# A change to a kernel

A Trainium2 kernel in Tile. Each change is traced through the code before it is run; then its result is given, and at the end why.

## The inputs

From the reference program:

~~~python
D_MODEL = 2048
BATCH = 1
SEQ = 256
DEPTH = 2
CHUNK = 64
Q_BLOCK = 128
D_MIX = D_MODEL
D_ATT = D_MIX // 2
D_SSM = D_MIX - D_ATT
N_HEADS = 8
HEAD_DV = D_ATT // N_HEADS
HEAD_DK = HEAD_DV // 2
SSM_GROUP = 16
N_GROUPS = D_SSM // SSM_GROUP
STATE = 64
N_BUCKETS = 32
MAX_DISTANCE = 128
EPS = 1e-6
NEG_INF = -1e30
D_IN = 4 * D_ATT + 2 * D_SSM
kernel_name = "hybrid_diffattn_s5_parallel_heads"
_drawn_inputs = setup_inputs
def setup_inputs(seed: int = 0) -> dict:
    key = jax.random.key(seed)
    ks = jax.random.split(key, 20)
    f32 = jnp.float32
    nrm = lambda k, shape, s: jax.random.normal(k, shape, f32) * s
    x = jax.random.normal(ks[0], (BATCH, SEQ, D_MODEL), f32)
    rel_bias = nrm(ks[1], (N_BUCKETS, N_HEADS), 0.1)
    pre_norm_g = 1.0 + nrm(ks[2], (DEPTH, D_MODEL), 0.02)
    post_norm_g = 1.0 + nrm(ks[3], (DEPTH, D_MODEL), 0.02)
    w_in = nrm(ks[4], (DEPTH, D_MODEL, D_IN), D_MODEL ** -0.5)
    lambda_q1 = nrm(ks[5], (DEPTH, HEAD_DK), 0.1)
    lambda_k1 = nrm(ks[6], (DEPTH, HEAD_DK), 0.1)
    lambda_q2 = nrm(ks[7], (DEPTH, HEAD_DK), 0.1)
    lambda_k2 = nrm(ks[8], (DEPTH, HEAD_DK), 0.1)
    subln_g = 1.0 + nrm(ks[9], (DEPTH, HEAD_DV), 0.02)
    ssm_a_re = -0.5 + nrm(ks[10], (DEPTH, N_GROUPS, STATE), 0.01)
    ssm_a_im = (math.pi * jnp.arange(STATE, dtype=f32))[None, None, :] + nrm(ks[11], (DEPTH, N_GROUPS, STATE), 0.01)
    ssm_log_dt = jax.random.uniform(ks[12], (DEPTH, N_GROUPS), f32, math.log(1e-3), math.log(1e-1))
    ssm_b_re = nrm(ks[13], (DEPTH, N_GROUPS, STATE, SSM_GROUP), (2 * SSM_GROUP) ** -0.5)
    ssm_b_im = nrm(ks[14], (DEPTH, N_GROUPS, STATE, SSM_GROUP), (2 * SSM_GROUP) ** -0.5)
    ssm_c_re = nrm(ks[15], (DEPTH, N_GROUPS, SSM_GROUP, STATE), (2 * STATE) ** -0.5)
    ssm_c_im = nrm(ks[16], (DEPTH, N_GROUPS, SSM_GROUP, STATE), (2 * STATE) ** -0.5)
    ssm_d = nrm(ks[17], (DEPTH, D_SSM), 1.0)
    w_glu = nrm(ks[18], (DEPTH, D_SSM, 2 * D_SSM), D_SSM ** -0.5)
    w_out = nrm(ks[19], (DEPTH, D_MIX, D_MODEL), D_MIX ** -0.5)
    return {"x": x, "rel_bias": rel_bias, "pre_norm_g": pre_norm_g, "post_norm_g": post_norm_g,
            "w_in": w_in, "lambda_q1": lambda_q1, "lambda_k1": lambda_k1,
            "lambda_q2": lambda_q2, "lambda_k2": lambda_k2, "subln_g": subln_g,
            "ssm_a_re": ssm_a_re, "ssm_a_im": ssm_a_im, "ssm_log_dt": ssm_log_dt,
            "ssm_b_re": ssm_b_re, "ssm_b_im": ssm_b_im, "ssm_c_re": ssm_c_re,
            "ssm_c_im": ssm_c_im, "ssm_d": ssm_d, "w_glu": w_glu, "w_out": w_out}
def setup_inputs(seed=0):
    import zlib
    import numpy as np
    out = dict(_drawn_inputs(seed))
    spreads = {}
    factors = {'subln_g': 2.802,
     'ssm_a_re': 8.0,
     'ssm_b_re': 3.039,
     'ssm_b_im': 3.097,
     'ssm_c_re': 3.063,
     'ssm_c_im': 3.01}
    for name, (base, spread) in spreads.items():
        noise = np.random.default_rng([zlib.crc32(name.encode()), seed]).standard_normal(out[name].shape)
        drawn = base * np.exp(spread * noise) if base else spread * noise
        out[name] = __import__('jax').numpy.asarray(drawn.astype(out[name].dtype))
    for name, factor in factors.items():
        out[name] = (out[name] * factor).astype(out[name].dtype)
    return out
~~~

## The kernel

This version passes the check below. Parts that the changes do not touch are left out, as marked.

~~~python
import math
from collections import deque
from contextlib import ExitStack
import concourse.bass as bass
import concourse.tile as tile
from concourse import mybir
from concourse._compat import with_exitstack
from concourse.masks import make_identity
F32 = mybir.dt.float32
F32R = mybir.dt.float32r
I32 = mybir.dt.int32
AF = mybir.ActivationFunctionType
ALU = mybir.AluOpType
AX = mybir.AxisListType
DEPTH = 2
D = 2048
HEADS = 8
NPAIR = 32
EPS = 1e-6
NK = 3.0 / 16.0
DK = math.sqrt(D)
NEG = -1e30
MAGIC = 12582912.0
SC = 70
# ... lines 25 to 27 left out
TB = 38
PG = 1
CAP = 1500.0
RES = 0.0
SA = 51
SD = 2
SB = (75, 65)
SE = (2, 2)
PB = (80, 79)
PD = (1, 1)
F0 = 7
EB = 400
W3 = 4
WB = 1
LT = 6
LB = 2
SX = 144
NA = 2
TPS = ([(0, 1024), (1024, 1024)], [(0, 512), (512, 768), (1280, 768)])
WY = 2
UB = 1500
YS = (3, 3)
GELU_C = math.sqrt(2.0 / math.pi)
BUCKET_STARTS = [0, 1, 2, 3, 4, 5, 6, 7, 8, 12, 16, 23, 32, 46, 64, 91]
COL = {"q": 0, "k": 1024, "v": 2048, "za": 3072, "u": 4096, "zs": 5120}
@with_exitstack
def hybrid_trunk(ctx: ExitStack, tc, x, rel_bias, pre_norm_g, post_norm_g, w_in, lambda_q1, lambda_k1,
# ... lines 55 to 57 left out
    V, A, P, G, SY = nc.vector, nc.scalar, nc.tensor, nc.gpsimd, nc.sync
    cp = ctx.enter_context(tc.tile_pool(name="cp", bufs=1))
    rp = ctx.enter_context(tc.tile_pool(name="rp", bufs=1))
    wp = ctx.enter_context(tc.tile_pool(name="wp", bufs=5))
    sp = ctx.enter_context(tc.tile_pool(name="sp", bufs=3))
    tp = ctx.enter_context(tc.tile_pool(name="tp", bufs=3))
    t5 = ctx.enter_context(tc.tile_pool(name="t5", bufs=2))
    ty = ctx.enter_context(tc.tile_pool(name="ty", bufs=1))
    scp = ctx.enter_context(tc.tile_pool(name="sc", bufs=1))
    st = ctx.enter_context(tc.tile_pool(name="st", bufs=2))
    pa = ctx.enter_context(tc.tile_pool(name="pa", bufs=4, space=bass.MemoryType.PSUM))
    pb = ctx.enter_context(tc.tile_pool(name="pb", bufs=4, space=bass.MemoryType.PSUM))
    dp = ctx.enter_context(tc.tile_pool(name="dp", bufs=1, space=bass.MemoryType.DRAM))
    def R(i, name, dt=F32):
        return rp.tile([128, 2048], dt, tag=f"r{i}", name=name)
    def side(name):
        return pb.tile([128, 512], F32, tag="side", name=name)
    def acc(name):
        return pa.tile([128, 512], F32, tag="acc", name=name)
    def tmp(name):
        return tp.tile([128, 256], F32, tag="tmp", name=name)
    def tmp5(name):
        return t5.tile([128, 512], F32, tag="tmp5", name=name)
    load = [0.0]
    pload = [0.0]
    def tpose(o, i, idn):
        P.transpose(o, i, idn)
        pload[0] += 0.85 * i.shape[0]
    def cost(o):
        n = 1
        for d in o.shape[1:]:
            n *= d
        load[0] += 68 + n / 0.96
        return 68 + n / 0.96
    def mm4(o, l, r, start, stop):
        n, m = r.shape[-1], l.shape[-1]
        pload[0] += max(4 * n, 512) / 2.4 / (128 // max(m, 32)) * (1.0 if m > 64 else 1.7)
        mm(o, l, r, start, stop)
    def mm(o, l, r, start, stop):
        P.matmul(o, lhsT=l, rhs=r, start=start, stop=stop, skip_group_check=True)
    def tt(o, a, b, op):
        V.tensor_tensor(o, a, b, op=op)
        return cost(o)
    def mul(o, a, b):
        return tt(o, a, b, ALU.mult)
    def stt(o, a, s, b, op0, op1):
        V.scalar_tensor_tensor(out=o, in0=a, scalar=s, in1=b, op0=op0, op1=op1)
        return cost(o)
    def ts(o, a, s1, s2, op0, op1=None):
        if op1 is None:
            V.tensor_scalar(o, a, s1, None, op0=op0)
        else:
            V.tensor_scalar(o, a, s1, s2, op0=op0, op1=op1)
        return cost(o)
    def act(o, i, f, **kw):
        A.activation(out=o, in_=i, func=f, **kw)
    ident = cp.tile([128, 128], F32, name="ident")
    ones = cp.tile([128, 128], F32, name="ones")
    eye16 = cp.tile([128, 16], F32, name="eye16")
    bias = cp.tile([128, HEADS, 256], F32, name="bias")
    prm = cp.tile([128, 50], F32, name="prm")
    apow = cp.tile([128, 2, 64, 4], F32, name="apow")
    a4s = cp.tile([128, 2, 64], F32, name="a4s")
    cf = cp.tile([128, 2, 64], F32, name="cf")
    nlam = cp.tile([128, 2], F32, name="nlam")
    rbc = cp.tile([128, 256], F32, name="rbc")
    rst = cp.tile([128, 2, 2], F32, name="rst")
    ssx = cp.tile([128, 2, 5], F32, name="ssx")
    sso = cp.tile([128, 2, 5], F32, name="sso")
    t0t = cp.tile([128, 8, 64], F32, name="t0t")
    kt = cp.tile([128, 4, 2, 64], F32, name="kt")
    tabs = dp.tile([128, 3072], F32, name="tabs")
    tab = dp.tile([8, 384], F32, name="tab")
    uds = dp.tile([128, 2048], F32, name="uds")
    xsave = dp.tile([256, D], F32, name="xsave")
# ... lines 133 to 139 left out
    for l in range(DEPTH):
        chunks += [(l, "U4", n) for n in range(4)] + [(l, "u", b) for b in range(4, 8)]
        for seg in ("q", "k"):
            chunks += [(l, seg, b) for b in range(8)]
        for n in range(2):
            for seg in ("v", "za"):
                chunks += [(l, seg, 4 * n + j) for j in range(4)]
        for seg, n in (("zs", 8), ("glu", 8), ("out", 16)):
            chunks += [(l, seg, b) for b in range(n)]
    NCH = len(chunks)
    LAYER = NCH // DEPTH
    raw = {}
    split = {}
    def emit_dma(hs):
        if hs >= 2 * NCH:
            return
        l, seg, b = chunks[hs // 2]
        h = hs % 2
        t = wp.tile([128, 1024], F32, tag="raw", name="raw")
        raw[hs] = t
        if seg in ("u", "q", "k"):
            c0 = COL[seg] + 128 * b
            src = w_in_v[l][:, 8 * h:8 * h + 8, c0:c0 + 128]
        elif seg == "glu":
            k0, c0 = 4 * (b % 2) + 2 * h, 1024 * (1 - b // 2 % 2) + 512 * (b // 4)
            src = w_glu_v[l][:, k0:k0 + 2, c0:c0 + 512]
        elif seg == "U4":
            src = w_in_v[l][:, 4 * b + 2 * h:4 * b + 2 * h + 2, COL["u"]:COL["u"] + 512]
        elif seg == "out":
            k0, c0 = 4 * (b % 4) + 2 * h, 512 * (b // 4)
            src = w_out_v[l][:, k0:k0 + 2, c0:c0 + 512]
        else:
            k0, c0 = 4 * (b % 4) + 2 * h, COL[seg] + 512 * (b // 4)
            src = w_in_v[l][:, k0:k0 + 2, c0:c0 + 512]
        tv = t.rearrange("p (k c) -> p k c", k=src.shape[1])
        if hs == 0:
            for kk in range(2):
                SY.dma_start(out=tv[:, kk], in_=src[:, kk])
        else:
            SY.dma_start(out=tv, in_=src)
    weave = deque()
    late = {}
    urgent = deque()
    def fill(budget, force=False):
        while (budget > 0 and weave) or (urgent and (force or budget > 0)):
            if urgent:
# ... lines 186 to 195 left out
    def emit_hi(hs, halves=False):
# ... lines 197 to 202 left out
        elif hs == 2 * LAYER - LB:
            hold = rp.tile([128, 2048], F32R, tag="U", name="hold")
            hi = hold[:, 0:1024]
            late[hs] = hold[:, 1024:2048]
        else:
            hi = sp.tile([128, 1024], F32R, tag="hi", name="hi")
        for p in range(1 + halves):
            c = slice(512 * p, 512 * p + 512) if halves else slice(0, 1024)
            act(hi[:, c], raw[hs][:, c], AF.Copy)
        split[hs] = (hi, None)
    def emit_lo(hs, budget, halves=False):
# ... lines 214 to 216 left out
        lo = late[hs] if hs in late else sp.tile([128, 1024], F32R, tag="lo", name="lo")
        hf = hi.bitcast(F32)
        if (weave and budget > 0) or urgent:
            budget = UB if urgent else budget
            fill(budget / 3)
            for p in range(2):
                c = slice(512 * p, 512 * p + 512)
                tt(lo[:, c], src[:, c], hf[:, c], ALU.subtract)
                fill(budget / 3)
        elif halves:
            for p in range(2):
                c = slice(512 * p, 512 * p + 512)
                tt(lo[:, c], src[:, c], hf[:, c], ALU.subtract)
        else:
            tt(lo, src, hf, ALU.subtract)
        split[hs] = (hi, lo)
    def newton_ops(o, v, n, i=0):
        y = st.tile([128, n], F32, tag=f"nwy{n}{i}", name="nwy")
        h = st.tile([128, n], F32, tag=f"nwh{n}{i}", name="nwh")
        yield ts(y.bitcast(I32), v.bitcast(I32), -0.5, float(0x5F380000), ALU.mult, ALU.add)
        yield mul(h, y, y)
        yield mul(h, h, v)
        yield stt(h, h, -10.0 / 3.0, h, ALU.add, ALU.mult)
        yield ts(v, v, 9.0 / 64.0, None, ALU.mult)
        yield stt(y, h, 5.0, y, ALU.add, ALU.mult)
        yield mul(h, y, y)
        yield mul(h, h, v)
        yield stt(o, h, -3.0, y, ALU.add, ALU.mult)
    def newton(o, v, n):
        for _ in newton_ops(o, v, n):
            pass
    S = {}
    gens = []
    starts = {}
    def at(hs, g):
        starts.setdefault(hs, []).append(g)
    waiting = {}
    def advance(g):
        waiting.pop(g, None)
        try:
            r = next(g)
            if r:
                waiting[g] = r
        except StopIteration:
            gens.remove(g)
    def run_first(hs):
        gens.extend(starts.pop(hs, []))
        for g in list(gens):
            if g not in waiting:
                advance(g)
    def run_second():
        room = 4
        again = True
        while again:
            again = False
            for g in list(gens):
                if waiting.get(g, 9) <= room:
                    room -= waiting[g]
                    advance(g)
                    again = True
    def until(key):
        while key not in S:
            yield
# ... lines 280 to 293 left out
    def params_gen():
# ... lines 295 to 309 left out
        def T(nm):
            names.setdefault(nm, len(names))
            return w[:, names[nm]]
        act(T("ar"), ps[:, 0:64], AF.Copy)
        act(T("ai"), ps[:, 64:128], AF.Copy)
        act(T("ld"), ps[:, 128:192], AF.Copy)
        act(bt[0:8, 1024:1344], ps[0:8, 192:512], AF.Copy)
        act(bt[0:8, 1344:1408], ps2[0:8, 0:64], AF.Copy)
        act(prm[:, 32:50], ps2[:, 64:82], AF.Copy)
        weave.append(params_ops(T, bt))
        SY.dma_start(out=tab, in_=bt[0:8, 1024:1408])
# ... lines 321 to 335 left out
    def both(*gs):
        gs = list(gs)
        while gs:
            for g in list(gs):
                try:
                    yield next(g)
                except StopIteration:
                    gs.remove(g)
    def params_ops(T, bt):
# ... lines 345 to 360 left out
        def trig_ops():
            t, n, r, x2, s, c = T("tt"), T("tn"), T("tr"), T("x2"), T("sn"), T("cs")
            yield ts(t, T("th"), 1.0 / (2 * math.pi), MAGIC, ALU.mult, ALU.add)
            yield ts(n, t, MAGIC, None, ALU.subtract)
# ... lines 365 to 389 left out
        def cf_ops():
            yield ts(T("nr"), pr[0], 1.0, None, ALU.subtract)
            yield mul(T("den"), T("ar"), T("ar"))
            yield mul(T("d2"), T("ai"), T("ai"))
            yield tt(T("den"), T("den"), T("d2"), ALU.add)
            V.reciprocal(out=T("den"), in_=T("den"))
            yield cost(T("den"))
            for o, p, q, op in ((0, T("nr"), pi[0], ALU.add), (1, pi[0], T("nr"), ALU.subtract)):
                yield mul(T("d2"), p, T("ar"))
                yield mul(T("d3"), q, T("ai"))
                yield tt(T("d2"), T("d2"), T("d3"), op)
                yield mul(cf[:, o], T("d2"), T("den"))
        def pow_ops():
            for e, s, o in ((1, 0, 0), (2, 1, 0), (3, 1, 1)):
                yield mul(T("p2"), pr[s], pr[o])
                yield mul(T("p3"), pi[s], pi[o])
                yield tt(pr[e], T("p2"), T("p3"), ALU.subtract)
                yield mul(T("p2"), pr[s], pi[o])
                yield mul(T("p3"), pi[s], pr[o])
                yield tt(pi[e], T("p2"), T("p3"), ALU.add)
        yield from both(cf_ops(), pow_ops())
        V.tensor_copy(a4s[:, 1], pi[3])
# ... lines 412 to 419 left out
        act(le, le, AF.Exp)
        yield tt(bt[0:2, 1794:1795], le[:, 1:2], le[:, 0:1], ALU.subtract)
        yield ts(bt[0:2, 1796:1798], ident[0:2, 0:2], bt[0:2, 1794:1795], None, ALU.mult)
        S["lam"] = True
    def prep_gen(l, slots):
        K = f"{l}"
# ... lines 426 to 442 left out
        for a in range(2):
            for hb in range(2):
# ... lines 445 to 450 left out
                for d in range(2):
                    rows = slice(64 * d, 64 * d + 64)
                    act(cmv[rows, 16 * hb:16 * hb + 16, a, 16 * d:16 * d + 16], psv[rows, :, d], AF.Copy,
                        scale=1.0 if a == 0 else -1.0)
                    act(ccv[rows, a, 16 * hb:16 * hb + 16], psv[rows, :, d], AF.Copy)
        yield from until("pw")
        while l and not S["zfree"]:
            yield
        if l == 0:
            zb = rp.tile([128, 4096], F32, tag="big", name="zb")
# ... lines 461 to 477 left out
        yield
        act(t0t, ps.rearrange("p (b q) -> p b q", b=8), AF.Copy)
        yield
        dd = tcn[:, 896:1024].rearrange("p (b c) -> p b c", b=8)
        mul(dd, eye16.unsqueeze(1).to_broadcast([128, 8, 16]), dsk[l].unsqueeze(2).to_broadcast([128, 8, 16]))
        tt(t0t[:, :, 48:64], t0t[:, :, 48:64], dd, ALU.add)
        S["cmfree" + K] = True
        if l:
# ... lines 486 to 492 left out
        for b0 in range(0, 8, nb):
# ... lines 494 to 504 left out
            for b, ps in zip(range(b0, b0 + nb), pss):
                psv = ps.rearrange("p (h a g q) -> p h a g q", h=2, a=2, g=2)
                wv = wi[b // 4].rearrange("p (b h r a q) -> p b h r a q", b=4, h=2, r=2, a=2)[:, b % 4]
                for r in range(2):
                    for g in range(2):
                        act(wv[64 * g:64 * g + 64, :, r], psv[64 * r:64 * r + 64, :, :, g], AF.Copy)
            if l and b0 == WB - 1:
                for _ in range(WY):
# ... lines 513 to 515 left out
    def z_ops(l, bv, zt, tcn):
        cfl = [cf[:, a, 32 * l:32 * l + 32] for a in range(2)]
        apl = [apow[:, a, 32 * l:32 * l + 32, :] for a in range(2)]
        for hf in range(2):
# ... lines 520 to 527 left out
            yield mul(t, bi, ci)
            yield tt(zl[:, 0], zl[:, 0], t, ALU.subtract)
            yield mul(zl[:, 1], bi, cr)
            yield mul(t, br, ci)
            yield tt(zl[:, 1], zl[:, 1], t, ALU.add)
            z0 = [zl[:, a].unsqueeze(2).to_broadcast([128, 16, 3, 16]) for a in range(2)]
            ap = [apl[a][:, ms, 0:3][:, :, ::-1].unsqueeze(3).to_broadcast([128, 16, 3, 16]) for a in range(2)]
            t = tcn[:, 0:768].rearrange("p (m e c) -> p m e c", e=3, c=16)
            yield mul(zv[:, 0, :, 0:3], z0[0], ap[0])
            yield mul(t, z0[1], ap[1])
            yield tt(zv[:, 0, :, 0:3], zv[:, 0, :, 0:3], t, ALU.subtract)
            yield mul(zv[:, 1, :, 0:3], z0[1], ap[0])
            yield mul(t, z0[0], ap[1])
            yield tt(zv[:, 1, :, 0:3], zv[:, 1, :, 0:3], t, ALU.add)
        S[f"z{l}"] = True
    def g_ops(l, ccv, tcn, gslots):
# ... lines 544 to 547 left out
        for hf in range(2):
# ... lines 549 to 555 left out
            yield mul(tg, cc[1], ap[1])
            yield tt(gv[:, :, 0], gv[:, :, 0], tg, ALU.subtract)
            yield mul(gv[:, :, 1], cc[0], ap[1])
            yield mul(tg, cc[1], ap[0])
# ... lines 560 to 563 left out
    def build(l, m):
# ... lines 565 to 571 left out
        for i in range(2):
            k = 2 * m + i
            act(S["hthi"][:, k], pss[i][:, 256 * i:256 * i + 256], AF.Copy, scale=pre_g[l][:, k:k + 1])
        for i in range(2):
            k = 2 * m + i
            stt(S["htlo"][:, k], pss[i][:, 256 * i:256 * i + 256], pre_g[l][:, k:k + 1],
                S["hthi"].bitcast(F32)[:, k], ALU.mult, ALU.subtract)
    def rstd_gen(l):
        xt = S["xt"]
        for n in range(4):
# ... lines 582 to 584 left out
            yield
        dg = tmp("dg")
        def ops():
            v = st.tile([128, 2], F32, tag="nv", name="nv")
            V.tensor_reduce(out=v, in_=ssx, axis=AX.X, op=ALU.add)
            yield 70
            yield from newton_ops(rst[:, 0], v, 2)
            yield ts(rst[:, 1], rst[:, 0], -0.5 * NK * DK, None, ALU.mult)
            yield ts(rst[:, 0], rst[:, 0], -NK * DK, None, ALU.mult)
            for t in range(2):
                yield ts(dg[:, 128 * t:128 * t + 128], ident, rst[:, 0, t:t + 1], None, ALU.mult)
            S[f"rst{l}"] = True
# ... lines 597 to 600 left out
        mm4(ps[:, 0:256], ones, dg, True, True)
        act(rbc, ps[:, 0:256], AF.Copy)
        S[f"rbc{l}"] = True
        yield
    def u_store(b0):
        cut = lambda t: t.rearrange("p (m b c) -> p m (b c)", m=4, b=8)[:, :, 64 * b0:64 * b0 + 256]
        SY.dma_start(out=cut(uds), in_=cut(S["u"]))
    def u_load(b0):
        src = uds.rearrange("(q g n) (m r) -> g m n q r", q=4, g=2, m=4)
        dst = S["U"].rearrange("p (q b) c -> p q (b c)", q=4)
        c = slice(64 * b0, 64 * b0 + 256)
        for g in range(2):
            for m in range(4):
                r = 64 * g + 16 * m
                SY.dma_start(out=dst[r:r + 16, :, c], in_=src[g, m, :, :, c])
    def toep_gen(l):
        S["t0"] = R(0, "t0").rearrange("p (j k i q c) -> p j k i q c", j=4, k=2, i=4, q=4)
        G.memset(S["t0"], 0.0)
        yield from until(f"cmfree{l}")
        yield 1
        ps = side("psu")
        for j in range(4):
            tpose(ps[:, 128 * j:128 * j + 128], t0t[:, 2 * j:2 * j + 2].rearrange("p k c -> p (k c)"), ident)
        yield
        for g in range(2):
            act(kt[:, :, g].rearrange("p j (q c) -> p j q c", q=4),
                ps.rearrange("p (j q g c) -> p j q g c", j=4, q=4, g=2)[:, :, :, g], AF.Copy)
        tv = S["t0"].rearrange("p j k i q c -> p j k i (q c)")
        yield
        for i in range(4):
            yield
            for g in range(2):
                for k in range(2):
                    SY.dma_start(out=tv[64 * g:64 * g + 16 * i + 16, :, k, i], in_=kt[64 * k + 48 - 16 * i:64 * k + 64, :, g])
        yield
    def s_gen(l):
        yield from until(f"wi{l}")
        H = rp.tile([128, 2, NPAIR, 64], F32, tag="big", name="H")
        S["H"] = H
        G.memset(H[:, :, :, 0:1], 0.0)
        U = S["U"]
        for b0 in range(0, 8, 2):
            while b0 >= 4 and not S["u2"]:
                yield
            yield 2
            pss = [side("pss") for _ in range(2)]
            for b, ps in zip((b0, b0 + 1), pss):
                wi = S[f"wi{l}"][b // 4]
                for q in range(4):
                    for a in range(2):
                        for g in range(2):
                            rows = slice(64 * g, 64 * g + 64)
                            c = 256 * a + 64 * q
                            mm4(ps[rows, c:c + 64], wi[rows, b % 4, 2 * q + a], U[rows, 8 * q + b], True, True)
            yield
            for b, ps in zip((b0, b0 + 1), pss):
                psv = ps.rearrange("p (a q c) -> p a q c", a=2, q=4)
                act(H[:, :, 4 * b:4 * b + 4, 1:64], psv[:, :, :, 0:63], AF.Copy)
        yield
        weave.append(scan_ops(l))
    def scan_ops(l):
        H = S["H"]
        ar = apow[:, 0, 32 * l:32 * l + 32, 3].unsqueeze(1).to_broadcast([128, 2, 32])
        ai = a4s[:, :, 32 * l:32 * l + 32]
        for s in range(2, 64):
            t1 = scp.tile([128, 2, 32], F32, tag="sc1", name="sc1")
            t2 = scp.tile([128, 2, 32], F32, tag="sc2", name="sc2")
            yield mul(t1, H[:, :, :, s - 1], ar) + SC
            yield mul(t2, H[:, ::-1, :, s - 1], ai)
            yield tt(t1, t1, H[:, :, :, s], ALU.add) + SC
            yield tt(H[:, :, :, s], t1, t2, ALU.add) + SC
        S[f"h{l}"] = True
    def y_gen(l, j):
        H, U = S["H"], S["U"]
# ... lines 675 to 679 left out
        py = [side("psy"), side("psz")]
        for q in range(4):
            for a in range(3):
                for k in range(2):
                    b = 2 * j + k
                    for g in range(2):
                        rows = slice(64 * g, 64 * g + 64)
                        po = py[g][64 * k:64 * k + 64, 64 * q:64 * q + 64]
                        if a < 2:
                            mm(po, H[rows, a, 4 * b + q], gc[rows, k, q, a], a == 0, False)
                        else:
                            mm(po, U[rows, 8 * q + b], S["t0"][rows, j, k, :, q], False, True)
                        pload[0] += 45
        S[f"ym{l}{j}"] = True
        yield
        yt = ty.tile([128, 1024], F32, tag="y", name="y")
        y, sq = yt[:, 0:512], yt[:, 512:1024]
        for g in range(2):
            pv = py[g][:, 0:256].rearrange("p (q i c) -> p i q c", q=4, i=4)
            cut = lambda t: t.rearrange("p (i q g c) -> p i q g c", q=4, i=4, g=2)[:, :, :, g]
            act(cut(y), pv, AF.Copy)
            act(cut(sq), pv, AF.Square, scale=math.sqrt(0.044715))
        stt(sq, sq, 1.0, y, ALU.add, ALU.mult)
# ... lines 703 to 714 left out
        yield
        hv = S["ghi"].rearrange("p (b c i) -> p i b c", b=8, i=4)[:, :, 2 * j:2 * j + 2]
        lv = S["glo"].rearrange("p (b c i) -> p i b c", b=8, i=4)[:, :, 2 * j:2 * j + 2]
        yv = pg.rearrange("p (i b c) -> p i b c", i=4, b=2)
        act(hv, yv, AF.Copy)
        tt(lv, yv, hv.bitcast(F32), ALU.subtract)
        S[f"y{l}{j}"] = True
    BLK = (slice(256, 384), slice(0, 256))
    def soft_gen(l, h):
        q, k = S["q"], S["k"]
        if h == 0:
            S["att"] = R(2, "att")
            S["as"] = st.tile([128, 3, 16], F32, tag="as", name="as")
# ... lines 728 to 734 left out
            for m in range(2):
                rows = slice(64 * m, 64 * m + 64)
                mm4(lg[m][:, o:o + n], q[rows, 256 * h + 128 * t:256 * h + 128 * t + 128], k[rows, 256 * h:256 * h + n], True, True)
        yield
        mx = st.tile([128, 4], F32, tag="mx", name="mx")
        sm = st.tile([128, 4], F32, tag="sm", name="sm")
        for m, p in enumerate((w_, e_)):
            for b, bb in enumerate((slice(128, 256), slice(0, 256))):
                V.tensor_tensor_reduce(out=p[:, BLK[b]], in0=lg[m][:, BLK[b]], in1=bias[:, h, bb], op0=ALU.add,
                                       op1=ALU.min, scale=-1.0, scalar=3e38, accum_out=mx[:, 2 * m + b:2 * m + b + 1])
                cost(p[:, BLK[b]])
        for m, p in enumerate((w_, e_)):
            for b in range(2):
                j = 2 * m + b
                act(p[:, BLK[b]], p[:, BLK[b]], AF.Exp, scale=-1.0, bias=mx[:, j:j + 1], accum_out=sm[:, j:j + 1])
        yield
        rc = s1[:, 0:2, 2 * h:2 * h + 2]
        V.reciprocal(out=rc, in_=sm.rearrange("p (m b) -> p m b", m=2))
        load[0] += 72
        cc = st.tile([128, 2], F32, tag="cc", name="cc")
        stt(cc, sm[:, 0:2], nlam[:, l:l + 1], rc[:, 1], ALU.mult, ALU.mult)
        for b in range(2):
            stt(w_[:, BLK[b]], e_[:, BLK[b]], cc[:, b:b + 1], w_[:, BLK[b]], ALU.mult, ALU.add)
        S[f"w{l}{h}"] = True
    def pv_gen(l, h):
        yield from until(f"w{l}{h}")
        v, za, s1 = S["v"], S["za"], S["as"]
        w_ = S["att"][:, 384 * (h % 4):384 * (h % 4) + 384]
        yield 1
        ps = side("pwt")
        for j in range(3):
            tpose(ps[:, 128 * j:128 * j + 128], w_[:, 128 * j:128 * j + 128], ident)
        yield
        wt = scp.tile([128, 384], F32, tag="wt", name="wt")
        act(wt, ps[:, 0:384], AF.Copy)
        yield 1
        po = side("po")
        vv = v.rearrange("p (t c) -> p t c", t=2)[:, :, 128 * h:128 * h + 128]
        mm4(po[:, 0:128], wt[:, 256:384], vv[:, 0], True, True)
        mm4(po[:, 128:256], wt[:, 0:128], vv[:, 0], True, False)
        mm4(po[:, 128:256], wt[:, 128:256], vv[:, 1], False, True)
        yield
        for b in range(2):
            j = tmp("junk")
            act(j[:, 0:128], po[:, 128 * b:128 * b + 128], AF.Square, accum_out=s1[:, 2, 2 * h + b:2 * h + b + 1])
        zv = za.rearrange("p (t c) -> p t c", t=2)[:, :, 128 * h:128 * h + 128]
        mul(zv, zv, po[:, 0:256].rearrange("p (t c) -> p t c", t=2))
        S[f"att{l}{h}"] = True
        if h % 4 == 3:
            w = slice(2 * (h - 3), 2 * (h - 3) + 8)
            sc = st.tile([128, 8], F32, tag=f"scal{h // 4}", name="scal")
            lam_init = 0.8 - 0.6 * math.exp(-0.3 * l)
            def ops():
                a = st.tile([128, 8], F32, tag="a8", name="a8")
                yield mul(a, s1[:, 2, w], s1[:, 0, w])
                yield stt(a, a, 1.0 / 128, s1[:, 0, w], ALU.mult, ALU.mult)
                yield ts(a, a, EPS, None, ALU.add)
                yield from newton_ops(sc, a, 8)
                yield stt(sc, sc, -NK * (1.0 - lam_init), s1[:, 0, w], ALU.mult, ALU.mult)
                yield mul(sc.rearrange("p (h t) -> p h t", t=2), sc.rearrange("p (h t) -> p h t", t=2),
                          rst[:, 1].unsqueeze(1).to_broadcast([128, 4, 2]))
                S[f"scal{l}{h // 4}"] = sc
            yield
            urgent.append(ops())
    def attfin_gen(l, h):
        yield from until(f"scal{l}{h // 4}")
        sc = S[f"scal{l}{h // 4}"]
        za = S["za"]
        for t in range(2):
            c = slice(1024 * t + 128 * h, 1024 * t + 128 * h + 128)
            act(za[:, c], za[:, c], AF.Copy, scale=sc[:, 2 * (h % 4) + t:2 * (h % 4) + t + 1])
        yield
        yield 1
        ps = side("psf")
        for t in range(2):
            tpose(ps[:, 128 * t:128 * t + 128], za[:, 1024 * t + 128 * h:1024 * t + 128 * h + 128], ident)
        yield
        act(S["mxhi"][:, h], ps[:, 0:256], AF.Copy, scale=subg[l])
        stt(S["mxlo"][:, h], ps[:, 0:256], subg[l], S["mxhi"].bitcast(F32)[:, h], ALU.mult, ALU.subtract)
        yield
    def evac(l, seg, b, ac):
        if seg in ("U4", "u"):
            yield from until(f"rbc{l}")
            for j, a in enumerate(ac):
                bb = j if seg == "U4" else b
                o = S["u"].rearrange("p (m b c) -> p b c m", m=4, b=8)[:, bb]
                mul(o, a[:, 0:256].rearrange("p (c m) -> p c m", m=4),
                    rbc.rearrange("p (c m) -> p c m", m=4))
        elif seg in ("q", "k"):
            stt(S[seg][:, 256 * b:256 * b + 256], ac[0][:, 0:256], 0.125 if seg == "q" else 1.0, rbc, ALU.mult, ALU.mult)
        elif seg == "v":
            for t in range(2):
                c0 = 1024 * t + 512 * (b // 4)
                act(S["v"][:, c0:c0 + 512], ac[t], AF.Copy, scale=rst[:, 0, t:t + 1])
        elif seg in ("za", "zs"):
            th = []
            for t in range(2):
                th.append(tmp5("th"))
                act(th[t], ac[t], AF.Tanh, scale=rst[:, 1, t:t + 1])
            yield
            for t in range(2):
                c0 = 1024 * t + 512 * (b // 4)
                stt(S[seg][:, c0:c0 + 512], th[t], 1.0, ac[t], ALU.add, ALU.mult)
        elif seg == "glu":
            n = b // 4
            if b % 4 == 1:
                S["th"] = [tmp5("thg") for _ in range(2)]
                for t in range(2):
                    act(S["th"][t], ac[t], AF.Tanh, scale=0.25)
                yield
                for t in range(2):
                    c0 = 1024 * t + 512 * n
                    stt(S["th"][t], S["th"][t], 1.0, S["zs"][:, c0:c0 + 512], ALU.add, ALU.mult)
            else:
                g = S["th"]
                for t in range(2):
                    stt(g[t], ac[t], rst[:, 1, t:t + 1], g[t], ALU.mult, ALU.mult)
                yield
                for p in range(2):
                    yield 1
                    ps = side("psm")
                    for i in range(2):
                        for t in range(2):
                            c = 128 * (2 * p + i)
                            tpose(ps[:, 256 * i + 128 * t:256 * i + 128 * t + 128], g[t][:, c:c + 128], ident)
                    k = 8 + 4 * n + 2 * p
                    psv = ps.rearrange("p (i c) -> p i c", i=2)
                    act(S["mxhi"][:, k:k + 2], psv, AF.Copy, scale=0.25)
                    stt(S["mxlo"][:, k:k + 2], psv, 0.25, S["mxhi"].bitcast(F32)[:, k:k + 2], ALU.mult, ALU.subtract)
        elif seg == "out":
            n = b // 4
            for t in range(2):
                j = tmp5("junk")
                act(j, ac[t], AF.Square, accum_out=sso[:, t, n:n + 1])
            if n == 3:
                for t in range(2):
                    act(S["mg"][:, t, 1536:2048], ac[t], AF.Copy, scale=-NK * DK)
                return
            for t in range(2):
                stt(S["mg"][:, t, 512 * n:512 * n + 512], ac[t], -NK * DK, S["pg"][:, 512 * n:512 * n + 512], ALU.mult, ALU.mult)
        yield
    def main(hs, only=None):
        i, h = divmod(hs, 2)
        l, seg, b = chunks[i]
        hi, lo = split[hs]
        if seg == "U4":
            if i % LAYER == 0 and h == 0:
                S["acc"] = [acc(f"ac{j}") for j in range(4)]
            hv = hi.rearrange("p (k c) -> p k c", k=2)
            lv = lo.rearrange("p (k c) -> p k c", k=2)
            def one(kk, j):
                k = 4 * b + 2 * h + kk
                o = S["acc"][j][:, 0:256]
                c = slice(128 * j, 128 * j + 128)
                mm(o, hv[:, kk, c], S["hthi"][:, k], k == 0, False)
                mm(o, hv[:, kk, c], S["htlo"][:, k], False, False)
                mm(o, lv[:, kk, c], S["hthi"][:, k], False, k == 15)
            if b == 3 and h == 1:
                for j in range(4):
                    for kk in range(2):
                        one(kk, j)
            else:
                for kk in range(2):
                    for j in range(4):
                        one(kk, j)
            done = b == 3 and h == 1
        elif seg in ("u", "q", "k"):
            if h == 0:
                S["acc"] = [side("acu") if i % LAYER == 4 else acc("ac")]
            o = S["acc"][0][:, 0:256]
            hv = hi.rearrange("p (k c) -> p k c", k=8)
            lv = lo.rearrange("p (k c) -> p k c", k=8)
            for kk in range(8):
                k = 8 * h + kk
                mm(o, hv[:, kk], S["hthi"][:, k], k == 0, False)
                mm(o, hv[:, kk], S["htlo"][:, k], False, False)
                mm(o, lv[:, kk], S["hthi"][:, k], False, k == 15)
            done = h == 1
        else:
            nb = 2 if seg == "glu" else 4
            if b % nb == 0 and h == 0:
                S["acc"] = [acc("ac0"), acc("ac1")]
            hv = hi.rearrange("p (k c) -> p k c", k=2)
            lv = lo.rearrange("p (k c) -> p k c", k=2)
            if seg == "glu":
                assert f"y{l}{(2 * b + h) % 4}" in S
                ah, al = (S[n].rearrange("p (k c) -> p k c", k=8) for n in ("ghi", "glo"))
            else:
                ah, al = (S["mxhi"], S["mxlo"]) if seg == "out" else (S["hthi"], S["htlo"])
            done = b % nb == nb - 1 and h == 1
            kl = 4 * nb - 1
            if only is not None:
                done = False
                order = ((0, only), (1, only))
            else:
                order = ((0, 0), (1, 0), (0, 1), (1, 1)) if done else ((0, 0), (0, 1), (1, 0), (1, 1))
            for kk, t in order:
                k = 4 * (b % nb) + 2 * h + kk
                o = S["acc"][t]
                c = slice(128 * t, 128 * t + 128)
                mm(o, ah[:, k, c], hv[:, kk], k == 0, False)
                mm(o, ah[:, k, c], lv[:, kk], False, False)
                mm(o, al[:, k, c], hv[:, kk], False, k == kl)
        if done:
            S["done"] = evac(l, seg, b, S["acc"])
    def norm_ops(t):
        v = st.tile([128, 1], F32, tag=f"nv{t}", name="nv")
        V.tensor_reduce(out=v, in_=sso[:, t], axis=AX.X, op=ALU.add)
        yield
        yield from newton_ops(S["rs2"][:, t:t + 1], v, 1, t)
    def rowend(t):
        j = tmp5("junk")
        act(j, S["acc"][t], AF.Square, accum_out=sso[:, t, 3:4])
        act(S["mg"][:, t, 1536:2048], S["acc"][t], AF.Copy, scale=-NK * DK)
        for _ in norm_ops(t):
            pass
    def late_mg(eng, ts=(0, 1)):
        for t in ts:
            eng.tensor_tensor(S["mg"][:, t, 1536:2048], S["mg"][:, t, 1536:2048], S["pg"][:, 1536:2048], op=ALU.mult)
    def add_ops(l, t, pieces, store):
        xt, mg = S["xt"], S["mg"]
        for c0, n in pieces:
            c = slice(c0, c0 + n)
            stt(xt[t][:, c], mg[:, t, c], S["rs2"][:, t:t + 1], xt[t][:, c], ALU.mult, ALU.add)
            if store:
                dst = out[0] if l == DEPTH - 1 else xsave
                SY.dma_start(out=dst[128 * t:128 * t + 128, c], in_=xt[t][:, c])
            yield
    def residual(l, c0, n):
        for t in range(2):
            for _ in add_ops(l, t, [(c0, n)], True):
                pass
    def hooks(l, s):
        if s == 1:
            at(cur[0], rstd_gen(l))
        if s == 8:
            S["u"] = R(0, "u")
        if s == 17:
            S["q"] = R(5, "q")
            S["k"] = R(6, "k")
        if s == 48:
            S["v"] = R(7, "v")
            S["za"] = R(1, "za")
        if s == 81:
            S["zs"] = R((3, 8)[l], "zs")
        if s == 96:
            S["mxhi"] = rp.tile([128, 16, 256], F32R, tag="hthi", name="mxhi")
            S["mxlo"] = rp.tile([128, 16, 256], F32R, tag="htlo", name="mxlo")
        if s == 104:
            S["pg"] = R(7, "pg")
            SY.dma_start(out=S["pg"], in_=post_norm_g[l].unsqueeze(0).to_broadcast([128, D]))
        if s == 112:
            S["mg"] = rp.tile([128, 2, D], F32, tag="big", name="mg")
        if s == 96 and l + 1 < DEPTH:
            S["prep"] = prep_gen(l + 1, (8, (8, 2), (4, 3)))
            at(cur[0], S["prep"])
        if s == 124:
            S["xt"] = [R(0, "xt0"), R(1, "xt1")]
            for t in range(2):
                src = x[0] if l == 0 else xsave
                SY.dma_start(out=S["xt"][t], in_=src[128 * t:128 * t + 128])
        if s == 11:
            S["U"] = rp.tile([128, NPAIR, 64], F32, tag="U", name="U")
        if s in (11, 17):
            u_store(0 if s == 11 else 4)
        if s in (12, 18):
            u_load(0 if s == 12 else 4)
        if s == 15:
            at(cur[0], s_gen(l))
        if s == 21:
            at(cur[0], toep_gen(l))
        S["u2"] = s >= 20
        S["zfree"] = s >= 113
        S["wfree"] = l > 0
        for h in range(8):
            if s == (SA + SD * h if h < 4 else SB[l] + SE[l] * (h - 4)):
                at(cur[0], soft_gen(l, h))
            if s == (63 + h if h < 4 else PB[l] + PD[l] * (h - 4)):
                at(cur[0], pv_gen(l, h))
        for j in range(4):
            if s == Y0[l] + YS[l] * j:
                at(cur[0], y_gen(l, j))
        for h in range(8):
            if s == 96 + h:
                at(cur[0], attfin_gen(l, h))
    def warm(n):
        w = acc("warm")
        for _ in range(n):
            mm(w[:, 0:128], ones, ones, True, True)
    cur = [0]
    BUDS = (2250.0, 2200.0)
    BUDL = 2100.0
    with tc.manual_schedule():
        V.memset(ones, 1.0)
        make_identity(nc, ident)
        V.memset(ssx[:, :, 4:5], EPS * D)
        V.memset(sso[:, :, 4:5], EPS * D)
        S["xt"] = [R(0, "xt0"), R(1, "xt1")]
        def load_x(n):
            for t in range(2):
                SY.dma_start(out=S["xt"][t][:, 512 * n:512 * n + 512], in_=x[0, 128 * t:128 * t + 128, 512 * n:512 * n + 512])
        act(cf[:, 0, 0:2], ones[:, 0:2], AF.Tanh)
        load_params()
        load_x(0)
        emit_dma(0)
        emit_dma(1)
        load_x(1)
        emit_dma(2)
        load_x(2)
        emit_dma(3)
        emit_dma(4)
        load_x(3)
        warm(6)
        ps = side("psg")
        P.transpose(ps[:, 0:32], S["pt"][0:32, 0:128], ident[0:32, 0:32])
        act(prm[:, 0:32], ps[:, 0:32], AF.Copy)
        warm(W1)
        at(PG, params_gen())
        at(2, prep_gen(0, (3, (1, 7), (4, 8))))
        S["done"] = None
        bal = 0.0
        for hs in range(2 * NCH):
            cur[0] = hs
            i, h = divmod(hs, 2)
            l, s = divmod(hs, 2 * LAYER)
            load[0] = pload[0] = 0.0
            if s == 0:
                if S["done"] is not None:
                    for _ in S["done"]:
                        pass
                    S["done"] = None
                if l:
                    S["rs2"] = st.tile([128, 2], F32, tag="rs2", name="rs2")
                    rowend(0)
                    for _ in add_ops(l - 1, 0, [(0, 512)], False):
                        pass
                    for q in range(hs - LB, hs):
                        main(q, 1)
                S["hthi"] = rp.tile([128, 16, 256], F32R, tag="hthi", name="hthi")
                S["htlo"] = rp.tile([128, 16, 256], F32R, tag="htlo", name="htlo")
                if l:
                    S["wfree"] = True
                    for _ in range(NA):
                        advance(S["prep"])
                    warm(W3)
                    rowend(1)
                    for _ in add_ops(l - 1, 1, [(0, 256), (256, 256)], False):
                        pass
                build(l, 0)
                if not l:
                    emit_hi(0, True)
                    emit_lo(0, 0, True)
                build(l, 1)
                if l:
                    for t in range(2):
                        SY.dma_start(out=xsave[128 * t:128 * t + 128, 0:512], in_=S["xt"][t][:, 0:512])
                    residual(l - 1, 512, 256)
                else:
                    emit_hi(1)
                    emit_lo(1, 0)
                    emit_dma(5)
                    warm(W2)
            emit_dma(hs + 6)
            if S["done"] is not None:
                gens.insert(0, S["done"])
                S["done"] = None
            hooks(l, s)
            if hs + 2 not in split:
                emit_hi(hs + 2)
            if l and 1 <= s <= 3:
                residual(l - 1, 512 * s + 256, 256)
                if s == 1:
                    late_mg(V)
                if s < 3:
                    residual(l - 1, 512 * s + 512, 256)
            run_first(hs)
            bal = min(bal, CAP) + (BUDL if not l and s >= 44 else BUDS[l]) + pload[0] - load[0] - 1130
            load[0] = 0.0
            emit_lo(hs + 2, 0 if s >= SX else min(bal, EB) if s < F0 else bal - RES)
            bal -= max(0.0, load[0] - 1130)
            held = hs in late or 2 * LAYER - LB <= hs < 2 * LAYER
            main(hs, 0 if held else None)
            pload[0] = 0.0
            run_second()
            bal += pload[0]
            if s < 6:
                build(l, s + 2)
        S["rs2"] = st.tile([128, 2], F32, tag="rs2", name="rs2")
        for t in range(2):
            if t:
                for q in range(2 * NCH - LT, 2 * NCH):
                    main(q, 1)
            rowend(t)
            late_mg(G, (t,))
            for _ in add_ops(DEPTH - 1, t, TPS[t], True):
                pass
        assert not gens and not weave and not starts, (gens, weave, starts)
_INS = ["x", "rel_bias", "pre_norm_g", "post_norm_g", "w_in", "lambda_q1", "lambda_k1", "lambda_q2", "lambda_k2",
        "subln_g", "ssm_a_re", "ssm_a_im", "ssm_log_dt", "ssm_b_re", "ssm_b_im", "ssm_c_re", "ssm_c_im", "ssm_d",
        "w_glu", "w_out"]
_OUTS = [((1, 256, 2048), "float32")]
def _onehot(np):
    o = np.zeros((32, 384), np.float32)
    for r in range(383):
        rel = r - 255
        n = abs(rel)
        b = max(i for i, s in enumerate(BUCKET_STARTS) if s <= n)
        o[b + (16 if rel > 0 else 0), r] = 1.0
    return o
def kernel(**inputs):
    import numpy as _np
    import concourse.bacc as _bacc
    import concourse.tile as _tile
    from concourse import mybir as _mybir
    from concourse.bass_utils import run_bass_kernel_spmd as _run
    nc = _bacc.Bacc("TRN2", target_bir_lowering=False, num_devices=1)
    arrays, args = {}, []
    for name in _INS:
        a = _np.ascontiguousarray(inputs[name])
        arrays[f"in_{name}_dram"] = a
        args.append(nc.dram_tensor(f"in_{name}_dram", a.shape, _mybir.dt.from_np(a.dtype), kind="ExternalInput").ap())
    a = _onehot(_np)
    arrays["in_onehot_dram"] = a
    args.append(nc.dram_tensor("in_onehot_dram", a.shape, _mybir.dt.from_np(a.dtype), kind="ExternalInput").ap())
    for i, (shape, dtype) in enumerate(_OUTS):
        dt = _mybir.dt.from_np(_np.dtype(dtype))
        args.append(nc.dram_tensor(f"out_{i}_dram", shape, dt, kind="ExternalOutput").ap())
# ... lines 1162 to 1166 left out
~~~

## The check

Each version is built for the chip and then run in the instruction-level simulator with its race detector on. The run must end, and the outputs must be finite and agree with the reference within bounds. A version can fail by a data race, a semaphore race, a deadlock, NaN or inf, wrong values, a read of memory that it has not written, or a refusal by the build. The simulator fills memory that was never written with NaN and refuses most reads of bytes that still belong to an earlier tile. Tile gives a tile its slot at its first write; tiles of one tag take their slots in the order in which the code first writes them, while other ready work may be reordered; a deadlock over slots is found when the kernel is built.

## Change 1, to the kernel above

~~~diff
--- before.py
+++ after.py
@@ -813,6 +813,12 @@
         stt(S["mxlo"][:, h], ps[:, 0:256], subg[l], S["mxhi"].bitcast(F32)[:, h], ALU.mult, ALU.subtract)
         yield
     def evac(l, seg, b, ac):
+        if seg in ("u", "q", "k"):
+            j = tmp("join")
+            act(j, ac[0][:, 256:512], AF.Copy)
+            yield
+            tt(j, ac[0][:, 0:256], j, ALU.add)
+            ac = [j]
         if seg in ("U4", "u"):
             yield from until(f"rbc{l}")
             for j, a in enumerate(ac):
@@ -904,10 +910,10 @@
             o = S["acc"][0][:, 0:256]
             hv = hi.rearrange("p (k c) -> p k c", k=8)
             lv = lo.rearrange("p (k c) -> p k c", k=8)
+            full = S["acc"][0].rearrange("p (a c) -> p a c", a=2)
             for kk in range(8):
                 k = 8 * h + kk
-                mm(o, hv[:, kk], S["hthi"][:, k], k == 0, False)
-                mm(o, hv[:, kk], S["htlo"][:, k], False, False)
+                mm(full, hv[:, kk], S["ht"][:, k], k == 0, False)
                 mm(o, lv[:, kk], S["hthi"][:, k], False, k == 15)
             done = h == 1
         else:
@@ -978,8 +984,8 @@
         if s == 81:
             S["zs"] = R((3, 8)[l], "zs")
         if s == 96:
-            S["mxhi"] = rp.tile([128, 16, 256], F32R, tag="hthi", name="mxhi")
-            S["mxlo"] = rp.tile([128, 16, 256], F32R, tag="htlo", name="mxlo")
+            mx = rp.tile([128, 16, 2, 256], F32R, tag="ht", name="mx")
+            S["mxhi"], S["mxlo"] = mx[:, :, 0], mx[:, :, 1]
         if s == 104:
             S["pg"] = R(7, "pg")
             SY.dma_start(out=S["pg"], in_=post_norm_g[l].unsqueeze(0).to_broadcast([128, D]))
@@ -1070,8 +1076,8 @@
                         pass
                     for q in range(hs - LB, hs):
                         main(q, 1)
-                S["hthi"] = rp.tile([128, 16, 256], F32R, tag="hthi", name="hthi")
-                S["htlo"] = rp.tile([128, 16, 256], F32R, tag="htlo", name="htlo")
+                S["ht"] = rp.tile([128, 16, 2, 256], F32R, tag="ht", name="ht")
+                S["hthi"], S["htlo"] = S["ht"][:, :, 0], S["ht"][:, :, 1]
                 if l:
                     S["wfree"] = True
                     for _ in range(NA):
~~~

### Trace

1. The hunks, in order.
 - `evac` gains a prologue for "u", "q" and "k". It takes one `tmp("join")` ([128,256] F32, tag "tmp", 3 slots). ScalarE copies accumulator columns 256:512 into it, a `yield` follows, then VectorE adds columns 0:256, and `ac` becomes `[j]`.
 - `main`, branch u/q/k: one matmul into `full` ([128,2,256], a whole bank) with `S["ht"][:, k]` replaces the two matmuls by `hthi` and `htlo`. The `lv` matmul into `o` stays.
 - `hooks` at s == 96: one tile `mx` with tag "ht" replaces the "hthi" and "htlo" tiles, and `S["mxhi"]`, `S["mxlo"]` become strided views.
 - Layer start: `S["ht"]` with tag "ht", and `S["hthi"]`, `S["htlo"]` as views of it.

2. The wide matmul. Is the operand legal? The moving operand is 2*256 = 512 columns of F32R, and the output is 512 fp32 = 2048 bytes. The Trainium skill's PSUM page limits one matmul output to one 2 KiB bank, 512 fp32 columns. Both `acc` and `side` give [128,512] F32 tiles, so `full` covers exactly one bank, for `side("acu")` too. The stationary operand `hv[:, kk]` is 128 columns, as before. Legal.

3. The accumulation bits. At h = 0, kk = 0, k is 0 and `full` starts with `k == 0` true: bits of the bank are cleared, then set on all 512 columns. The `lv` matmul into columns 0:256 has start False and adds. At k = 7 and k = 8 (second half, h = 1) nothing starts, so both halves add. At k = 15 the last `lv` has stop True; `full` never does. That PSUM page states that `last_mm` behaves as 0x0, and `mm` passes `skip_group_check=True`. Columns 0:256 hold hi*hi + lo*hi, columns 256:512 hold hi*lo, and their sum is the former value. The arithmetic closes.

4. The join itself. ScalarE and VectorE read the accumulator after the last matmul through tracked accesses. `tt(j, ac[0][:, 0:256], j, ALU.add)` has one PSUM input and one SBUF input, within that page's limit of one PSUM tensor input. Writing `j` over itself is element by element at identical addresses. `mul(o, a[:, 0:256]...)` and `stt(S[seg]..., ac[0][:, 0:256], ...)` take a [128,256] tile, so the shapes hold.

5. The views. `S["ht"][:, :, 0]` is [128,16,256] with a row step of 512 elements. `S["hthi"][:, k]` gives [128,256], `S["mxhi"][:, k:k + 2]` gives [128,2,256] matching `psv`, and `ah[:, k, c]` gives [128,128]. `.bitcast(F32)` keeps the element size, and the printed code already bitcasts strided views (`hv.bitcast(F32)` in `y_gen`). Space: 16*2*256*4 = 32768 bytes per partition against two former tiles of 16384, unchanged. `tmp` adds no slots.

6. Who writes `ht` before the wide read? `build(l, 0)` and `build(l, 1)` run at s = 0 and `build(l, s + 2)` for s < 6, so m reaches 7 at s = 5 and k reaches 15. The first u chunk is at s = 8. Both halves are written. For the shared tag, the "out" pieces held back are finished by `main(q, 1)` ahead of the new `S["ht"]`, and `mx` is first written by `attfin_gen`, which starts at s = 96, runs from s = 97 at the earliest past its scaling yield, after the zs matmuls of s <= 95. Ordered.

7. The tmp slots. Can a join starve `dg`? The first join comes at s = 10. All four `acc` slots are held by U4 until its `evac` sees `rbc`; i = 4 uses `side("acu")` for this reason, and i = 5 at s = 10 needs an `acc`. So the passing order has `rbc` emitted by about that point, after `dg` was written. Part of `rstd_gen` is left out, so no more is claimed; nothing printed shows a cycle.

8. The added `yield`: when do the adds and the final writes now come out? In each trip the order is: insert `S["done"]` in `gens`, `hooks(l, s)`, `emit_hi`, `run_first(hs)`, `emit_lo`, `main`, `run_second`. A bare `yield` returns None, so `advance` puts nothing in `waiting`. `run_second` tests `waiting.get(g, 9) <= room` with room 4, and 9 fails. The generator therefore resumes only in the next trip's `run_first`. Each u/q/k evacuation ends one trip later than before.

9. Run for u. Chunks: U4 i = 0..3 (s 0..7), u b = 4..7 at i = 4..7 (s 8..15).
 - b = 4: done in `main` at s = 9; copy at s = 10; add and `mul` at s = 11.
 - b = 5: done at 11; copy at 12; `mul` at 13.
 - b = 6: done at 13; copy at 14; `mul` at 15.
 - b = 7: done at 15; inserted at 16; copy in `run_first(16)`; add and `mul` in `run_first(17)`.
 Formerly the `mul` of b = 7 was emitted in `run_first(16)`.

10. Who reads `S["u"]`? `if s in (11, 17): u_store(0 if s == 11 else 4)` sits in `hooks`. At s = 17 `u_store(4)` takes, for each of 4 m, columns 64*4 : 64*4 + 256 of the (b c) axis, meaning blocks b = 4, 5, 6, 7. It is emitted in `hooks(l, 17)`, ahead of `run_first(17)`. So the DMA read of block b = 7 precedes in program order the only `mul` that writes block 7. Tile derives dependencies from program order, so the store waits on blocks 4..6 and the later `mul` waits on the store as a write after a read. No ordering puts the write first.

11. What do those bytes hold? In layer 0 `S["u"] = R(0, "u")` takes tag r0, whose earlier tile was `S["xt"][0] = R(0, "xt0")`. The U4 and b = 4..6 writes cover blocks 0..6 only. Block 7 (64 columns for each m) has not been written under "u" and still belongs to xt0, so the read is of an earlier tile's bytes. The check refuses this. If it did not, the stale x values would go through `uds` to `U` and give wrong results.

12. The other readers of the delayed trip. `u_store(0)` at s = 11 reads b = 0..3, written by U4's evacuation, which has no new yield. The last k block is done at s = 47, copied at 48 and written at 49, ahead of `soft_gen` starting at SA = 51. These close.

13. Weighing: the arithmetic, bank use and views hold. The fault is `u_store(4)` at s = 17 reading block 7 before its write, certain on every schedule and met first in layer 0. The forecast is a refused read of bytes still belonging to the earlier tile; wrong values are the fallback.

Verdict before the run: it reads memory that it has not written, or goes out of bounds (chance of passing: 4 in 100).

### Result

The version read memory that it had not written, or went out of bounds.

~~~text
RuntimeError: Attempt to read data for sbuf tensor u_605 (id: 76) accessed memory that's potentially conflicting with
  - xt0_118 (line 72, id: 21)
~~~

## Trying a fix

Steps 10 and 11 found it. `u_605` (id 76) is the tile `u_store(4)` reads in `hooks(l, 17)`; `xt0_118` (line 72, id 21) held tag r0 before. The store must follow `run_first(17)`; moving store and load one trip keeps the join's yield.

~~~diff
--- before.py
+++ after.py
@@ -1002,7 +1002,7 @@
         if s == 11:
             S["U"] = rp.tile([128, NPAIR, 64], F32, tag="U", name="U")
-        if s in (11, 17):
+        if s in (11, 18):
             u_store(0 if s == 11 else 4)
-        if s in (12, 18):
+        if s in (12, 19):
             u_load(0 if s == 12 else 4)
         if s == 15:
~~~

At s = 18 the store follows the block 7 `mul` of `run_first(17)`. The load at 19 still precedes `S["u2"]` at 20, and `t0` claims r0 only at 21. No tile or slot is added, and the build already accepted the joins' slots. The remaining risk lies behind the first fault: the wide accumulation and the strided `mx` views in later segments have not yet been shown to give right values. Chance of passing: 88 in 100.

The patched version passed the check.

The run confirms that the store after `run_first(17)` reads only written blocks, and that the wide matmul, the views and the join pass the check; the patched version was not run on a chip. The patch cures the fault and keeps the whole change. The store and the load are emitted one trip later. The store's move was not tested without the load's: in `hooks` the load stands after the store, so a load at 18 would also keep that order.

## Why change 1 failed

The rule comes from the code and the message: dependencies follow the order of emission, and a tile's bytes belong to the earlier tile until written. Before the change the same store at 17 was protected by the block 7 `mul` emitted in `run_first(16)`.

A chip would be harmed: the store would send stale x values for block 7 through `uds` to `U`, and the later `mul` waits on that store (not run).

The trace in hindsight. Steps 8 to 10 decided it, and they hold; step 11 named the earlier owner that the message names. Step 7 rests in part on the left-out lines of `rstd_gen`, and said so. The patched version keeps the wide matmul, the views and the join, so the doubts of steps 2 to 7 raise nothing in the check. The wrong values that step 11 gives as fallback were not run.

To carry over. When a `yield` is added to a generator driven once per trip, recount the trip in which its last write is emitted and compare it with every reader emitted at a fixed trip number, including readers emitted earlier in that same trip.
